# A change to a kernel

A Trainium2 kernel in Tile for eight cores. Each change is traced through the code before it is run; then its result is given, and at the end why.

## The inputs

From the reference program:

~~~python
D_MODEL = 1024
BATCH = 1
SEQ = 2048
DEPTH = 1
MIX_WIDTH = D_MODEL
ATTN_HEAD_DIM = 64
ATTN_WIDTH = MIX_WIDTH // 2
ATTN_HEADS = ATTN_WIDTH // ATTN_HEAD_DIM
ATTN_KV_HEADS = ATTN_HEADS // 4
ATTN_KV_WIDTH = ATTN_KV_HEADS * ATTN_HEAD_DIM
WINDOW = 128
ATTN_BLOCK = 128
HGRN_KEY_DIM = 128
HGRN_WIDTH = MIX_WIDTH - ATTN_WIDTH
HGRN_HEADS = HGRN_WIDTH // HGRN_KEY_DIM
HGRN_VAL_DIM = HGRN_WIDTH // HGRN_HEADS
HGRN_KEY_WIDTH = HGRN_HEADS * HGRN_KEY_DIM
CHUNK = 64
IN_SPLITS = (ATTN_WIDTH, ATTN_KV_WIDTH, ATTN_KV_WIDTH, HGRN_KEY_WIDTH, HGRN_KEY_WIDTH, HGRN_WIDTH, HGRN_WIDTH)
IN_COLS = sum(IN_SPLITS)
IN_OFFSETS = tuple(int(s) for s in np.cumsum(IN_SPLITS)[:-1])
D_FF = ((8 * D_MODEL) // 3 + 255) // 256 * 256
CONV_WIDTH = 3
N_MOD = 6
EPS = 1e-6
kernel_name = "hymba_style_swa_sink_hgrn2_convffn_adaln"
_drawn_inputs = setup_float32
def setup_float32(seed: int = 0) -> dict:
    key = jax.random.key(0)
    ks = jax.random.split(key, 18)
    f32 = jnp.float32
    def normal(k, shape, scale):
        return jax.random.normal(k, shape, f32) * scale
    def gain(k, shape):
        return 1.0 + 0.05 * jax.random.normal(k, shape, f32)
    return {
        "x": normal(ks[0], (BATCH, SEQ, D_MODEL), 1.0),
        "c": normal(ks[1], (BATCH, D_MODEL), 1.0),
        "ada_w": normal(ks[2], (DEPTH, D_MODEL, N_MOD * D_MODEL), 0.5 * D_MODEL ** -0.5),
        "ada_b": normal(ks[3], (DEPTH, N_MOD * D_MODEL), 0.02),
        "mix_norm_g": gain(ks[4], (DEPTH, D_MODEL)),
        "w_in": normal(ks[5], (DEPTH, D_MODEL, IN_COLS), D_MODEL ** -0.5),
        "b_in": normal(ks[6], (DEPTH, IN_COLS), 0.02),
        "attn_sinks": normal(ks[7], (DEPTH, ATTN_HEADS), 0.5),
        "attn_out_g": gain(ks[8], (DEPTH, ATTN_WIDTH)),
        "hgrn_lb_logits": normal(ks[9], (DEPTH + 1, HGRN_KEY_WIDTH), 0.5),
        "hgrn_out_g": gain(ks[10], (DEPTH, HGRN_WIDTH)),
        "w_out": normal(ks[11], (DEPTH, MIX_WIDTH, D_MODEL), MIX_WIDTH ** -0.5),
        "ffn_norm_g": gain(ks[12], (DEPTH, D_MODEL)),
        "w_up": normal(ks[13], (DEPTH, D_MODEL, 2 * D_FF), D_MODEL ** -0.5),
        "conv_w": normal(ks[14], (DEPTH, CONV_WIDTH, D_FF), CONV_WIDTH ** -0.5),
        "conv_b": normal(ks[15], (DEPTH, D_FF), 0.02),
        "w_down": normal(ks[16], (DEPTH, D_FF, D_MODEL), D_FF ** -0.5),
        "final_norm_g": gain(ks[17], (D_MODEL,)),
    }
def setup_float32(seed=0):
    import zlib
    import numpy as np
    out = dict(_drawn_inputs(seed))
    spreads = {}
    factors = {'mix_norm_g': 4.266,
     'b_in': 4.078,
     'attn_sinks': 200.0,
     'attn_out_g': 25.741,
     'hgrn_lb_logits': 8.0,
     'hgrn_out_g': 7.74,
     'ffn_norm_g': 4.108,
     'conv_b': 26.143}
    for name, (base, spread) in spreads.items():
        noise = np.random.default_rng([zlib.crc32(name.encode()), seed]).standard_normal(out[name].shape)
        drawn = base * np.exp(spread * noise) if base else spread * noise
        out[name] = __import__('jax').numpy.asarray(drawn.astype(out[name].dtype))
    for name, factor in factors.items():
        out[name] = (out[name] * factor).astype(out[name].dtype)
    return out
def setup_inputs():
    return {k: jnp.asarray(v).astype(jnp.bfloat16) for k, v in setup_float32(0).items()}
~~~

## The kernel

This version passes the check below. Parts that the changes do not touch are left out, as marked.

~~~python
import numpy as np
import concourse.bass as bass
import concourse.tile as tile
from concourse import mybir
from concourse.libnrt import PhysicalAddress, get_dma_mask_from_physical, logical_to_physical_core_id
A = mybir.AluOpType
AF = mybir.ActivationFunctionType
AX = mybir.AxisListType
BF = mybir.dt.bfloat16
F32 = mybir.dt.float32
U8 = mybir.dt.uint8
EPS = 1e-6
ALL = [list(range(8))]
# ... lines 14 to 16 left out
def _tables():
# ... lines 18 to 40 left out
    rb = np.zeros((8, 128, 128), np.float32)
# ... lines 42 to 48 left out
def kernel(tc, ins, outs):
# ... lines 50 to 54 left out
    rb_d = nc.inline_tensor(rb_np, name="rank_bf")
    x, out = ins["x"], outs[0]
    V, S, P, T, Q = nc.vector, nc.scalar, nc.gpsimd, nc.tensor, nc.sync
    def mm(o, l, r, st, sp, **k):
        return T.matmul(o, lhsT=l, rhs=r, start=st, stop=sp, **k)
    def dep(inst, on, sync=True):
        tc.add_manual_dep(inst.ins, on.ins.name, mybir.DependencyInfo(
            mybir.DependencyClass.Sync if sync else mybir.DependencyClass.NoSync, mybir.DependencyReason.DATA))
    with tc.sbuf_pool(name="main", bufs=1) as mp, tc.sbuf_pool(name="wts", bufs=9) as wp, \
# ... lines 64 to 68 left out
        def ps(tag, shape, dt=F32):
            return pp.tile(shape, dt, name="ps_" + tag, tag=tag)
        cb = mt([128, 1024], BF, "cb")
        ident, triT, pat, ones, perm = (cb[:, a:b] for a, b in ((0, 128), (128, 256), (256, 768), (768, 896), (896, 1024)))
        masks = mt([128, 576], U8, "masks")
        rt = mt([128, 16], F32, "rt")
        rb = mt([128, 128], BF, "rb")
        stA = mt([128, 128], BF, "stA")
        stB = mt([128, 128], BF, "stB")
        vA = mt([128, 102], F32, "vA")
        vB = mt([128, 88], F32, "vB")
        Gf = mt([128, 8], F32, "Gf")
        modT = mt([128, 48], F32, "modT")
        xs = mt([128, 3, 1024], BF, "xs")
        x1 = mt([128, 2, 1024], BF, "x1")
        fg = mt([128, 1024], BF, "fg")
        gbm = mt([128, 1024], BF, "gbm")
        gbf = mt([128, 1024], BF, "gbf")
        h2T = mt([128, 8, 258], BF, "h2T")
        vT = mt([128, 22, 256], BF, "vT")
        ccol = mt([128, 1], BF, "ccol")
        scol = mt([128, 1], BF, "scol")
        mym = mt([128, 16], F32, "mym")
        mym2 = mt([128, 36], F32, "mym2")
# ... lines 93 to 97 left out
        def rstd(o, ss, n):
            V.tensor_scalar(out=o, in0=ss, scalar1=1.0 / n, scalar2=EPS, op0=A.mult, op1=A.add)
            P.tensor_tensor(out=o, in0=o, in1=nhalf[:, 0:o.shape[1]], op=A.pow)
        loads = []
        def load(o, i):
            d = Q.dma_start(out=o, in_=i)
            if len(loads) >= 3:
                dep(d, loads[-3])
            loads.append(d)
            return d
        def load_w(wt, src):
            load(wt[:, 0:4, 0:src.shape[2]], src[:, 0:4, :])
            load(wt[:, 4:8, 0:src.shape[2]], src[:, 4:8, :])
        ada = ins["ada_w"][0]
        with tc.sbuf_pool(name="p1", bufs=1) as p1:
            def t1(shape, dt, name, **k):
                return p1.tile(shape, dt, name=name, **k)
            w_ada1 = wtile("w_ada1")[:].rearrange("p a b -> p (a b)")[:, 0:2048]
            S.dma_start(out=ccol[:], in_=ins["c"].rearrange("o p -> p o"))
            Q.dma_start(out=w_ada1, in_=ada[:, 0:2048])
            S.dma_start(out=cb[:], in_=cb_d[:, :])
            pid = Q.partition_id()
            xb = x[0].rearrange("(b p) d -> b p d", p=128)
            Q.dma_start(out=xs[:, 1:3, :], in_=xb[bass.ds(pid * 2, 2)].rearrange("b p d -> p b d"))
            Q.dma_start(out=xs[:, 0, :], in_=xb[bass.ds((pid * 2 + 15) % 16, 1)].rearrange("b p d -> p (b d)"))
            P.memset(stA[:], 0.0)
            P.memset(stB[:], 0.0)
            rows = lambda ap, c=128: ap.rearrange("o (r c) -> (o r) c", c=c)
            P.dma_start(out=stA[0:48, :], in_=rows(ins["ada_b"]))
# ... lines 127 to 132 stand in the diff
            P.memset(nhalf[:], -0.5)
            W1 = 2 * 257 + 1
            d1 = t1([128, W1], BF, "d1")
            V.memset(d1[:], 0.0)
            for j in range(3):
                V.memset(d1[:, 257 * j:257 * j + 1], 1.0)
            zw = t1([128, 512], BF, "zw")
            V.memset(zw[:], 0.0)
            def warm(n):
                for _ in range(n):
                    pw = ps("att", [128, 512])
                    mm(pw[:], zw[:, 0:128], zw[:], True, True)
            warm(8)
            S.activation(scol[:], ccol[:], AF.Silu)
            pm = ps("mm", [128, 48])
            for j in range(16):
                mm(pm[:, j:j + 1], w_ada1[:, j * 128:(j + 1) * 128], scol[:], True, True)
            gate0 = V.tensor_copy(mym[:], pm[:, 0:16])
            with tc.collective(replica_groups=ALL, shared_outs=[ev1[:]], sems=1) as cc:
# ... lines 152 to 161 stand in the diff
                    for hf in range(2):
                        d = load(w[n][:, :, hf * 256:hf * 256 + 256], win[:, :, c0 + hf * 256:c0 + hf * 256 + 256])
                        dep(d, gate0)
                else:
                    load_w(w[n], win[:, :, c0:c0 + cn])
                if n == "q":
# ... lines 168 to 180 stand in the diff
            for n in range(2):
                wt = wtile("w_out%d" % n)
                load_w(wt, wo[:, :, n * 512:(n + 1) * 512])
                wout.append(wt)
            load(stB[0:66, :], ins["conv_w"].rearrange("o t (r c) -> (o t r) c", c=128))
            load(stB[66:88, :], rows(ins["conv_b"]))
            load(fg[:], ins["final_norm_g"].rearrange("(o d) -> o d", o=1).to_broadcast([128, 1024]))
            wup = ins["w_up"][0].rearrange("(k p) c -> p k c", p=128)
            wdn = ins["w_down"][0].rearrange("(k p) c -> p k c", p=128)
            def load_up(base, nm):
                l = []
                for gi in range(6):
                    wt = wtile("w_%s%d" % (nm, gi))
                    n = 512 if gi < 5 else 256
                    load_w(wt, wup[:, :, base + gi * 512:base + gi * 512 + n])
                    l.append(wt)
                return l
            wv = load_up(2816, "v")
            Fp, Fv, tots, kraw, Ks, qraw, Qs, score = [], [], [], [], [], [], [], []
            for g in range(2):
                f = t1([128, W1], F32, "Fp%d" % g)
                V.memset(f[:], 0.0)
                Fp.append(f)
                Fv.append(f[:, 0:514].rearrange("p (h t) -> p h t", t=257)[:, :, 1:257])
# ... lines 205 to 207 left out
            def junkt():
                return t1([128, 1024], BF, "junk", bufs=2)
# ... lines 210 to 225 left out
            pst = ps("tp", [128, 128], BF)
# ... lines 227 to 234 left out
            hT = t1([128, 8, 384], BF, "hT")
            for kk in range(8):
                tp = ps(("tp", "lev", "att", "mm")[kk % 4], [128, 384])
# ... lines 238 to 252 left out
            own = slice(128, 384)
            def projT(wt, c0, src, o):
                for kk in range(8):
                    m = mm(o, wt[:, kk, c0:c0 + 128], hT[:, kk, src], kk == 0, kk == 7)
                return m
            with tc.manual_schedule(engines={mybir.EngineType.PE}):
                for g in range(2):
                    pf = ps("mm", [128, 2, 256])
# ... lines 261 to 274 left out
                mineS = t1([128, 584], BF, "mineS")
                evS = t1([128, 8, 584], BF, "evS")
                KST = t1([128, 2, 4, 128], BF, "KST")
                Dm = mym2[:, 32:36]
                vi = t1([128, 2, 512], BF, "vi")
                def qproj(g):
                    pq = ps("mm", [128, 2, 256])
                    qr = t1([128, 2, 256], BF, "qraw%d" % g)
                    for h2 in range(2):
                        h = g * 2 + h2
                        lastq = projT(w["q"], h * 128, own, pq[:, h2, :])
                    for h2 in range(2):
                        h = g * 2 + h2
                        S.activation(qr[:, h2, :], pq[:, h2, :], AF.Silu, bias=b_in(6 + h))
                    qraw.append(qr)
                    qs = t1([128, 2, 256], BF, "Qs%d" % g)
                    V.tensor_tensor(out=qs[:], in0=qr[:], in1=Fv[g], op=A.mult)
                    Qs.append(qs)
                    return lastq
                for g in range(2):
                    tl = [Fv[g]]
                    n = 128
                    for l in range(7):
                        pv = tl[-1].rearrange("p h (b two) -> p h b two", two=2)
                        dst = t1([128, 2, n], F32, "tot%d_%d" % (g, l))[:]
                        V.tensor_tensor(out=dst, in0=pv[:, :, :, 0], in1=pv[:, :, :, 1], op=A.mult)
                        tl.append(dst)
                        n //= 2
# ... lines 303 to 308 stand in the diff
                vd = t1([128, 2, 128], BF, "vd")
                sg = t1([128, 2, 512], BF, "sg")
                qaT = t1([128, 4, 256], BF, "qaT")
# ... lines 312 to 326 stand in the diff
                        if kk == 3:
                            yield
                    S.activation(kT[:], pka[:], AF.Identity, bias=b_in(4))
                    yield
                    pva = ps("mm", [128, 3, 128])
                    for i in range(3):
                        for kk in range(8):
                            mm(pva[:, i, :], hT[:, kk, i * 128:(i + 1) * 128], w["kv"][:, kk, 128:256], kk == 0, False)
                        mm(pva[:, i, :], ones[0:1, :], brow[:, 1024:1152], False, True)
                        if i == 1:
                            yield
                    S.copy(va[:], pva[:])
                    P.tensor_tensor(out=vd[:], in0=va[:, 1:3, :], in1=va[:, 0:2, :], op=A.subtract)
                    pk2 = ps("mm", [128, 384])
# ... lines 341 to 357 stand in the diff
                            mm(pg[:], hT[:, kk, 128 + b * 128:256 + b * 128], w["g"][:, kk, :], kk == 0, False)
                            if kk == 3:
                                yield
                        mm(pg[:], ones[0:1, :], brow[:, 512:1024], False, True)
                        tg = t1([128, 512], BF, "tg1", bufs=2)
                        S.activation(tg[:], pg[:], AF.Tanh, scale=0.5)
                        V.scalar_tensor_tensor(out=sg[:, b, :], in0=tg[:], scalar=1.0, in1=pg[:], op0=A.add, op1=A.mult)
                        yield
                filler = fill()
                def fl(n=1):
                    for _ in range(n):
                        next(filler, None)
                scX = t1([128, 4, 128], BF, "scX")
                def lev_diag(g):
                    pl = ps("lev", [128, 4, 128])
                    for h2 in range(2):
                        for b in range(2):
                            mm(pl[:, h2 * 2 + b, :], kraw[g][:, h2, b * 128:(b + 1) * 128], qraw[g][:, h2, b * 128:(b + 1) * 128], True, True)
                    V.copy_predicated(score[g][:], masks[:, 0:128].unsqueeze(1).to_broadcast([128, 4, 128]), pl[:])
                anchors = []
                def lev_step(l, g):
                    B = 1 << l
                    nb = 256 // (2 * B)
                    qv = Qs[g][:].rearrange("p h (n two b) -> p h n two b", two=2, b=B)
                    kv = Ks[g][:].rearrange("p h (n two b) -> p h n two b", two=2, b=B)
                    if l < 7:
                        hn = 64 // B
                        pl = ps("lev", [128, 4, 64])
# ... lines 386 to 398 left out
                        pl = ps("lev", [128, 2, 128])
# ... lines 400 to 409 left out
                mixT = t1([128, 8, 256], BF, "mixT")
# ... lines 411 to 418 left out
                def att_scores(b, cp):
# ... lines 420 to 438 left out
                def att_t(b):
                    d = A_[b]
                    pe, den, es, nm = d["pe"], d["den"], d["es"], d["nm"]
                    V.tensor_tensor(out=es[:], in0=sinkf[:], in1=nm[:], op=A.add)
                    S.activation(es[:], es[:], AF.Exp)
                    ptp = ps("tp", [128, 8, 128], BF)
                    for h in range(8):
                        T.transpose(ptp[:, h, :], pe[:, h, :], ident)
                    d["pT"] = pT = t1([128, 8, 128], BF, "pT", bufs=2)
                    d["pTc"] = pTc = t1([128, 8, 128], BF, "pTc", bufs=2)
                    S.copy(pT[:], ptp[:])
                    V.tensor_tensor(out=pTc[:], in0=pT[:], in1=triT.unsqueeze(1).to_broadcast([128, 8, 128]), op=A.mult)
                    V.tensor_tensor(out=den[:], in0=den[:], in1=es[:], op=A.add)
                    V.reciprocal(den[:], den[:])
                def att_pv(b):
                    d = A_[b]
                    pT, pTc, den = d["pT"], d["pTc"], d["den"]
                    po = ps("tp", [128, 8, 64])
                    for h in range(8):
                        kvh = h // 4
                        mm(po[:, h, :], pT[:, h, :], va[:, b, kvh * 64:kvh * 64 + 64], True, False)
                        mm(po[:, h, :], pTc[:, h, :], vd[:, b, kvh * 64:kvh * 64 + 64], False, True)
                    d["at"] = at = t1([128, 512], BF, "at", bufs=2)
                    V.tensor_tensor(out=at[:].rearrange("p (h d) -> p h d", d=64), in0=po[:], in1=den[:].unsqueeze(2).to_broadcast([128, 8, 64]), op=A.mult)
                    ssa = t1([128, 1], F32, "ssa", bufs=2)
                    S.activation(junkt()[:, 0:512], at[:], AF.Square, accum_out=ssa[:])
                    rstd(ssa[:], ssa[:], 512)
                    d["dga"] = dga = t1([128, 128], BF, "dga", bufs=2)
                    V.tensor_scalar(out=dga[:], in0=ident, scalar1=ssa[:], scalar2=None, op0=A.mult)
                def att_out(b):
                    d = A_[b]
                    pt = ps("tp", [128, 4, 128])
# ... lines 471 to 474 left out
                O_ = [dict(), dict()]
                def hg_o(b):
                    po = ps("att", [128, 4, 128])
                    for h in range(4):
                        mm(po[:, h, :], score[h // 2][:, (h % 2) * 2 + b, :], vi[:, b, h * 128:(h + 1) * 128], h == 0, False, skip_group_check=True)
                        if b == 1:
                            mm(po[:, h, :], scX[:, h, :], vi[:, 0, h * 128:(h + 1) * 128], False, False, skip_group_check=True)
                    for h in range(4):
                        mm(po[:, h, :], Qs[h // 2][:, h % 2, b * 128:(b + 1) * 128], Sin[:, h, :], False, h == 3, skip_group_check=True)
                    ssr = t1([128, 4], F32, "ssr", bufs=2)
                    for h in range(4):
                        S.activation(junkt()[:, 0:128], po[:, h, :], AF.Square, accum_out=ssr[:, h:h + 1])
                    rstd(ssr[:], ssr[:], 128)
                    rc = t1([128, 4, 128], BF, "rc", bufs=2)
                    for h in range(4):
                        V.scalar_tensor_tensor(out=rc[:, h, :], in0=po[:, h, :], scalar=ssr[:, h:h + 1], in1=sg[:, b, h * 128:(h + 1) * 128], op0=A.mult, op1=A.mult)
                    O_[b]["rc"] = rc
                def hg_t(b):
                    rc = O_[b]["rc"]
                    pt = ps("tp", [128, 4, 128], BF)
                    for h in range(4):
                        T.transpose(pt[:, h, :], rc[:, h, :], ident)
                    for h in range(4):
                        if h < 2:
                            S.activation(mixT[:, 4 + h, b * 128:(b + 1) * 128], pt[:, h, :], AF.Copy, scale=vA[:, 90 + h:91 + h])
                    V.tensor_tensor(out=mixT[:, 6:8, b * 128:(b + 1) * 128], in0=pt[:, 2:4, :], in1=vA[:, 92:94].unsqueeze(2).to_broadcast([128, 2, 128]), op=A.mult)
                def oprojA(b, n):
                    po = O_[b][n] = ps("lev" if b else "mm", [128, 512])
                    for kk in range(4):
                        mm(po[:], mixT[:, kk, b * 128:(b + 1) * 128], wout[n][:, kk, :], kk == 0, False)
                def oprojB(b, n):
                    if n == 0:
                        O_[b]["ss1"] = t1([128, 2], F32, "ss1", bufs=2)
                    ss1 = O_[b]["ss1"]
                    cs = slice(n * 512, n * 512 + 512)
                    po = O_[b][n]
                    for kk in range(4, 8):
                        mm(po[:], mixT[:, kk, b * 128:(b + 1) * 128], wout[n][:, kk, :], False, kk == 7)
                    mg = t1([128, 512], BF, "mg", bufs=2)
                    V.tensor_tensor(out=mg[:], in0=po[:], in1=gbm[:, cs], op=A.mult)
                    V.tensor_tensor(out=x1[:, b, cs], in0=mg[:], in1=xs[:, 1 + b, cs], op=A.add)
                    S.activation(junkt()[:, 0:512], x1[:, b, cs], AF.Square, accum_out=ss1[:, n:n + 1])
                    if n == 1:
                        rs1 = t1([128, 1], F32, "rs1", bufs=2)
                        V.tensor_tensor(out=rs1[:], in0=ss1[:, 0:1], in1=ss1[:, 1:2], op=A.add)
                        rstd(rs1[:], rs1[:], 1024)
                        O_[b]["dg1"] = dg1 = t1([128, 128], BF, "dg1", bufs=2)
                        V.tensor_scalar(out=dg1[:], in0=ident, scalar1=rs1[:], scalar2=None, op0=A.mult)
                def h2_t(b):
                    dg1 = O_[b]["dg1"]
                    for hf in range(2):
                        tp = ps("tp", [128, 4, 128])
                        for u in range(4):
                            kk = hf * 4 + u
                            mm(tp[:, u, :], x1[:, b, kk * 128:(kk + 1) * 128], dg1[:], True, True)
                        for u in range(4):
                            kk = hf * 4 + u
                            dst = h2T[:, kk, 2 + b * 128:130 + b * 128]
                            if hf:
                                S.activation(dst, tp[:, u, :], AF.Identity, bias=modT[:, 24 + kk:25 + kk], scale=Gf[:, kk:kk + 1])
                            else:
                                V.tensor_scalar(out=dst, in0=tp[:, u, :], scalar1=Gf[:, kk:kk + 1], scalar2=modT[:, 24 + kk:25 + kk], op0=A.mult, op1=A.add)
                def vgrp(b, jq):
                    nj = 4 if jq < 5 else 2
                    pv = ps("mm", [128, 4, 128])
                    for u in range(nj):
                        for kk in range(8):
                            mm(pv[:, u, :], wv[jq][:, kk, u * 128:u * 128 + 128], h2T[:, kk, 2 + b * 128:130 + b * 128], kk == 0, kk == 7)
                    dst = vT[:, jq * 4:jq * 4 + nj, b * 128:(b + 1) * 128]
                    if jq % 2:
# ... lines 545 to 587 stand in the diff
                    fl()
                    lev_step(3, 0)
                    fl()
                    lev_step(3, 1)
                    fl()
                    cc.wait_inc(cc.sems[0], inc, acquire=[evS[:]])
                fl()
                lev_step(4, 0)
                fl()
                lev_step(4, 1)
                fl()
                att_scores(0, 0)
                lev_step(5, 0)
# ... lines 601 to 606 stand in the diff
                V.tensor_tensor(out=modT[:, 16:48], in0=modT[:, 16:48], in1=vA[:, 16:48], op=A.add)
                V.scalar_tensor_tensor(out=Gf[:], in0=modT[:, 32:40], scalar=1.0, in1=vA[:, 56:64], op0=A.add, op1=A.mult)
                mtb = t1([128, 48], BF, "mtb")
                V.tensor_copy(mtb[:, 16:48], modT[:, 16:48])
                V.tensor_copy(mtb[:, 0:16], modT[:, 0:16])
                pst = ps("tp", [128, 128], BF)
# ... lines 613 to 625 stand in the diff
                P.memset(z1[:], 0.0)
                for j in range(5):
                    P.memset(z1[:, 8 * j:8 * j + 1], 1.0)
                Zv = Z[:, 0:32].rearrange("p (h j) -> p h j", j=8)[:, :, 1:8]
                Zj = Zv.rearrange("p h j -> p j h")
                V.scalar_tensor_tensor(out=Zj, in0=es2[:, 1:8, 32:36], scalar=-1.0, in1=rt[:, 1:8].unsqueeze(2).to_broadcast([128, 7, 4]), op0=A.add, op1=A.mult)
                V.tensor_scalar(out=Zv, in0=Zv, scalar1=1.0, scalar2=None, op0=A.add)
# ... lines 633 to 644 stand in the diff
                dgs = []
                for n in range(28):
                    dg = t1([128, 128], BF, "dgs", bufs=20)
                    wc = Ws[:, n // 7 * 8 + n % 7:n // 7 * 8 + n % 7 + 1]
                    if n % 4 == 2:
                        P.tensor_scalar(out=dg[:], in0=ident, scalar1=wc, scalar2=None, op0=A.mult)
                    elif n % 4 == 0:
                        S.activation(dg[:], ident, AF.Copy, scale=wc)
                    else:
                        V.tensor_scalar(out=dg[:], in0=ident, scalar1=wc, scalar2=None, op0=A.mult)
                    dgs.append(dg)
                for gt, c0 in ((gbm, 16),):
                    for q in range(2):
                        pgb = ps("lev", [128, 4, 128])
                        for u in range(4):
# ... lines 660 to 667 stand in the diff
                    for j in range(7):
                        mm(pSi[:, h, :], dgs[h * 7 + j][:], evS[:, j, h * 128:(h + 1) * 128], j == 0, j == 6)
# ... lines 670 to 676 stand in the diff
                hg_t(0)
                att_out(1)
                oprojB(0, 0)
                oprojB(0, 1)
                hg_t(1)
                oprojA(1, 0)
                oprojA(1, 1)
                h2_t(0)
                oprojB(1, 0)
                oprojB(1, 1)
                for gt, c0 in ((gbf, 40),):
                    for q in range(2):
                        pgb = ps("lev", [128, 4, 128])
                        for u in range(4):
                            r = c0 + q * 4 + u
                            mm(pgb[:, u, :], ident[0:48, r:r + 1].to_broadcast([48, 128]), modR[:], True, True)
                        (V.tensor_copy if q else S.copy)(gt[:, q * 512:(q + 1) * 512], pgb[:].rearrange("p a b -> p (a b)"))
                for jq in range(2):
                    vgrp(0, jq)
                h2_t(1)
                V.tensor_copy(hl[:].rearrange("p (k t) -> p k t", t=2), h2T[:, :, 256:258])
                with tc.collective(replica_groups=ALL, shared_outs=[evH[:]], sems=1) as cc:
                    inc = cc.remote_dma_broadcast_einops(evH[:], hl[:], remote_sem=cc.sems[0], repeat="R p f -> S p R f")
                    cc.wait_inc(cc.sems[0], inc, acquire=[evH[:]])
# ... lines 701 to 708 left out
        with tc.sbuf_pool(name="p2", bufs=1, reuse_waits="tile") as p2:
# ... lines 710 to 719 left out
            NP = 4
# ... lines 721 to 726 left out
                pu = ps("att" if j % 2 else "lev", [128, 258])
# ... lines 728 to 738 left out
            for b in range(2):
                ss2 = p2.tile([128, 2], F32, name="ss2", bufs=2)
                for n in range(2):
                    po = ps("tp", [128, 512])
                    for j in range(22):
                        mm(po[:], aT[:, j, b * 128:(b + 1) * 128], wd[j // 4][:, j % 4, n * 512:(n + 1) * 512], j == 0, j == 21)
                    cs = slice(n * 512, n * 512 + 512)
# ... lines 746 to 756 left out
                with tc.collective(replica_groups=ALL, shared_outs=rv + ([evF[:]] if b == 0 else []), sems=NP + 1 - b) as cc:
                    for arm in tc.SwitchCoreId([mybir.EngineType.Pool], n=128):
# ... lines 759 to 761 left out
                        cc.wait_entry_barrier(synchronizes=rv)
                        if rk != 0:
                            m = get_dma_mask_from_physical(int(arm) % 128, tgt)
                            for i in range(NP):
                                cc.remote_dma(recv[b][i][:, rk, :], ob[b][:, i * W:(i + 1) * W], remote_sem=cc.sems[i], pid=tp_.pnc, routing_id=tp_.rid, dma_engine_mask=m)
                            if b == 0:
                                inc = cc.remote_dma_broadcast_einops(evF[:], hl[:], remote_sem=cc.sems[NP], repeat="R p f -> S p R f")
                                cc.wait_inc(cc.sems[NP], inc, acquire=[evF[:]])
                        else:
# ... lines 771 to 774 left out
                            if b == 0:
                                inc = cc.remote_dma_broadcast_einops(evF[:], hl[:], remote_sem=cc.sems[NP], repeat="R p f -> S p R f")
                                cc.wait_inc(cc.sems[NP], inc, acquire=[evF[:]])
                            for i in range(NP):
                                P.tensor_copy(recv[b][i][:, 0, :], ob[b][:, i * W:(i + 1) * W])
                                cc.wait_inc(cc.sems[i], tot, acquire=[recv[b][i][:]])
                for i in range(NP):
                    Q.dma_start(out=outv[b][:, :, i * W:(i + 1) * W], in_=recv[b][i][:])
~~~

## The check

Each version is built for the chip and then run in the instruction-level simulator with its race detector on. The run must end, and the outputs must be finite and agree with the reference within bounds. A version can fail by a data race, a semaphore race, a deadlock, NaN or inf, wrong values, a read of memory that it has not written, or a refusal by the build. The simulator fills memory that was never written with NaN and refuses most reads of bytes that still belong to an earlier tile. Tile gives a tile its slot at its first write; tiles of one tag take their slots in the order in which the code first writes them, while other ready work may be reordered; a deadlock over slots is found when the kernel is built.

## Change 1, to the kernel above

~~~diff
--- before.py
+++ after.py
@@ -127,6 +127,8 @@
             P.dma_start(out=stA[48:56, :], in_=rows(ins["mix_norm_g"]))
             P.dma_start(out=stA[94:102, :], in_=rows(ins["hgrn_lb_logits"]))
             S.dma_start(out=stA[64:86, :], in_=rows(ins["b_in"]))
+            sink = t1([128, 8], BF, "sink")
+            brow = t1([1, 1152], BF, "brow")
             P.dma_start(out=stA[56:64, :], in_=rows(ins["ffn_norm_g"]))
             P.dma_start(out=stA[86:90, :], in_=rows(ins["attn_out_g"]))
             P.dma_start(out=stA[90:94, :], in_=rows(ins["hgrn_out_g"]))
@@ -152,10 +154,8 @@
                 inc = cc.remote_dma_broadcast_einops(ev1[:], mym[:], remote_sem=cc.sems[0], repeat="R p f -> S p R f")
                 cc.wait_inc(cc.sems[0], inc, acquire=[ev1[:]])
             win = ins["w_in"][0].rearrange("(k p) c -> p k c", p=128)
-            wcols = {"f": (1280, 512), "q": (768, 512), "i": (1792, 512), "kv": (512, 256), "qa": (0, 512), "g": (2304, 512)}
+            wcols = {"f": (1280, 512), "q": (768, 512), "kv": (512, 256), "qa": (0, 512), "i": (1792, 512), "g": (2304, 512)}
             w = {}
-            sink = t1([128, 8], BF, "sink")
-            brow = t1([1, 1152], BF, "brow")
             for n, (c0, cn) in wcols.items():
                 w[n] = wtile("w_" + n)
                 if n == "f":
@@ -168,13 +168,13 @@
                     load(masks[:], masks_d[:, :])
                     load(brow[:, 0:1024], ins["b_in"][:, 1792:2816])
                     load(brow[:, 1024:1152], ins["b_in"][:, 640:768])
+                if n == "kv":
+                    load(sink[:], ins["attn_sinks"][:, :].to_broadcast([128, 8]))
+                    load(rb[:], rb_d[bass.ds(pid, 1)].rearrange("a p f -> p (a f)"))
                 if n == "i":
                     w_ada2 = wtile("w_ada2")[:].rearrange("p a b -> p (a b)")
                     load(w_ada2[:, 0:2048], ada[:, 2048:4096])
                     load(w_ada2[:, 2048:4096], ada[:, 4096:6144])
-                if n == "qa":
-                    load(rb[:], rb_d[bass.ds(pid, 1)].rearrange("a p f -> p (a f)"))
-                    load(sink[:], ins["attn_sinks"][:, :].to_broadcast([128, 8]))
             load(rt[:], rt_d[bass.ds(pid, 1)].rearrange("a p f -> p (a f)"))
             wout = []
             wo = ins["w_out"][0].rearrange("(k p) c -> p k c", p=128)
@@ -303,6 +303,9 @@
                     tots.append(tl)
                 qproj(0)
                 qproj(1)
+                ex0 = t1([128, 1], F32, "ex0")
+                S.activation(ex0[:], qraw[1][:, 1, 255:256], AF.Tanh)
+                S.activation(ex0[:], ex0[:], AF.Exp)
                 kT = t1([128, 384], BF, "kT")
                 kT2 = t1([128, 384], BF, "kT2")
                 va = t1([128, 3, 128], BF, "va")
@@ -312,15 +315,6 @@
                 bq = t1([128, 4], F32, "bq")
                 P.tensor_scalar(out=bq[:], in0=vA[:, 64:68], scalar1=0.125, scalar2=None, op0=A.mult)
                 def fill():
-                    for b in range(2):
-                        pi = ps("mm", [128, 512])
-                        for kk in range(8):
-                            mm(pi[:], hT[:, kk, 128 + b * 128:256 + b * 128], w["i"][:, kk, :], kk == 0, False)
-                            if kk == 3:
-                                yield
-                        mm(pi[:], ones[0:1, :], brow[:, 0:512], False, True)
-                        S.copy(vi[:, b, :], pi[:])
-                        yield
                     pka = ps("mm", [128, 384])
                     for kk in range(8):
                         mm(pka[:], w["kv"][:, kk, 0:128], hT[:, kk, :], kk == 0, kk == 7)
@@ -341,17 +335,35 @@
                     mm(pk2[:], perm, kT[:], True, True)
                     S.copy(kT2[:], pk2[:])
                     yield
-                    for g in range(2):
-                        pq = ps("mm", [128, 2, 256])
-                        for h2 in range(2):
-                            ch = g * 2 + h2
-                            projT(w["qa"], ch * 128, own, pq[:, h2, :])
-                            if h2 == 0:
+                    pq = ps("mm", [128, 2, 256])
+                    for h2 in range(2):
+                        ch = 0 + h2
+                        projT(w["qa"], ch * 128, own, pq[:, h2, :])
+                        if h2 == 0:
+                            yield
+                    for h2 in range(2):
+                        ch = 0 + h2
+                        S.activation(qaT[:, ch, :], pq[:, h2, :], AF.Identity, bias=bq[:, ch:ch + 1], scale=0.125)
+                    yield
+                    for b in range(2):
+                        pi = ps("mm", [128, 512])
+                        for kk in range(8):
+                            mm(pi[:], hT[:, kk, 128 + b * 128:256 + b * 128], w["i"][:, kk, :], kk == 0, False)
+                            if kk == 3:
                                 yield
-                        for h2 in range(2):
-                            ch = g * 2 + h2
-                            S.activation(qaT[:, ch, :], pq[:, h2, :], AF.Identity, bias=bq[:, ch:ch + 1], scale=0.125)
+                        mm(pi[:], ones[0:1, :], brow[:, 0:512], False, True)
+                        S.copy(vi[:, b, :], pi[:])
                         yield
+                    pq = ps("mm", [128, 2, 256])
+                    for h2 in range(2):
+                        ch = 2 + h2
+                        projT(w["qa"], ch * 128, own, pq[:, h2, :])
+                        if h2 == 0:
+                            yield
+                    for h2 in range(2):
+                        ch = 2 + h2
+                        S.activation(qaT[:, ch, :], pq[:, h2, :], AF.Identity, bias=bq[:, ch:ch + 1], scale=0.125)
+                    yield
                     for b in range(2):
                         pg = ps("mm", [128, 512])
                         for kk in range(8):
@@ -545,43 +557,92 @@
                         S.copy(dst, pv[:, 0:nj, :])
                     else:
                         V.tensor_copy(dst, pv[:, 0:nj, :])
+                O_ = [dict(), dict()]
+                def hg_o(b):
+                    po = ps("att", [128, 4, 128])
+                    for h in range(4):
+                        mm(po[:, h, :], score[h // 2][:, (h % 2) * 2 + b, :], vi[:, b, h * 128:(h + 1) * 128], h == 0, False, skip_group_check=True)
+                        if b == 1:
+                            mm(po[:, h, :], scX[:, h, :], vi[:, 0, h * 128:(h + 1) * 128], False, False, skip_group_check=True)
+                    for h in range(4):
+                        mm(po[:, h, :], Qs[h // 2][:, h % 2, b * 128:(b + 1) * 128], Sin[:, h, :], False, h == 3, skip_group_check=True)
+                    ssr = t1([128, 4], F32, "ssr", bufs=2)
+                    for h in range(4):
+                        S.activation(junkt()[:, 0:128], po[:, h, :], AF.Square, accum_out=ssr[:, h:h + 1])
+                    rstd(ssr[:], ssr[:], 128)
+                    rc = t1([128, 4, 128], BF, "rc", bufs=2)
+                    for h in range(4):
+                        V.scalar_tensor_tensor(out=rc[:, h, :], in0=po[:, h, :], scalar=ssr[:, h:h + 1], in1=sg[:, b, h * 128:(h + 1) * 128], op0=A.mult, op1=A.mult)
+                    O_[b]["rc"] = rc
+                def hg_t(b):
+                    rc = O_[b]["rc"]
+                    pt = ps("tp", [128, 4, 128], BF)
+                    for h in range(4):
+                        T.transpose(pt[:, h, :], rc[:, h, :], ident)
+                    for h in range(4):
+                        if h < 2:
+                            S.activation(mixT[:, 4 + h, b * 128:(b + 1) * 128], pt[:, h, :], AF.Copy, scale=vA[:, 90 + h:91 + h])
+                    V.tensor_tensor(out=mixT[:, 6:8, b * 128:(b + 1) * 128], in0=pt[:, 2:4, :], in1=vA[:, 92:94].unsqueeze(2).to_broadcast([128, 2, 128]), op=A.mult)
+                def oprojA(b, n):
+                    po = O_[b][n] = ps("lev" if b else "mm", [128, 512])
+                    for kk in range(4):
+                        mm(po[:], mixT[:, kk, b * 128:(b + 1) * 128], wout[n][:, kk, :], kk == 0, False)
+                def oprojB(b, n):
+                    if n == 0:
+                        O_[b]["ss1"] = t1([128, 2], F32, "ss1", bufs=2)
+                    ss1 = O_[b]["ss1"]
+                    cs = slice(n * 512, n * 512 + 512)
+                    po = O_[b][n]
+                    for kk in range(4, 8):
+                        mm(po[:], mixT[:, kk, b * 128:(b + 1) * 128], wout[n][:, kk, :], False, kk == 7)
+                    mg = t1([128, 512], BF, "mg", bufs=2)
+                    V.tensor_tensor(out=mg[:], in0=po[:], in1=gbm[:, cs], op=A.mult)
+                    V.tensor_tensor(out=x1[:, b, cs], in0=mg[:], in1=xs[:, 1 + b, cs], op=A.add)
+                    S.activation(junkt()[:, 0:512], x1[:, b, cs], AF.Square, accum_out=ss1[:, n:n + 1])
+                    if n == 1:
+                        rs1 = t1([128, 1], F32, "rs1", bufs=2)
+                        V.tensor_tensor(out=rs1[:], in0=ss1[:, 0:1], in1=ss1[:, 1:2], op=A.add)
+                        rstd(rs1[:], rs1[:], 1024)
+                        O_[b]["dg1"] = dg1 = t1([128, 128], BF, "dg1", bufs=2)
+                        V.tensor_scalar(out=dg1[:], in0=ident, scalar1=rs1[:], scalar2=None, op0=A.mult)
+                def h2_t(b):
+                    dg1 = O_[b]["dg1"]
+                    for hf in range(2):
+                        tp = ps("tp", [128, 4, 128])
+                        for u in range(4):
+                            kk = hf * 4 + u
+                            mm(tp[:, u, :], x1[:, b, kk * 128:(kk + 1) * 128], dg1[:], True, True)
+                        for u in range(4):
+                            kk = hf * 4 + u
+                            dst = h2T[:, kk, 2 + b * 128:130 + b * 128]
+                            if hf:
+                                S.activation(dst, tp[:, u, :], AF.Identity, bias=modT[:, 24 + kk:25 + kk], scale=Gf[:, kk:kk + 1])
+                            else:
+                                V.tensor_scalar(out=dst, in0=tp[:, u, :], scalar1=Gf[:, kk:kk + 1], scalar2=modT[:, 24 + kk:25 + kk], op0=A.mult, op1=A.add)
+                def vgrp(b, jq):
+                    nj = 4 if jq < 5 else 2
+                    pv = ps("mm", [128, 4, 128])
+                    for u in range(nj):
+                        for kk in range(8):
+                            mm(pv[:, u, :], wv[jq][:, kk, u * 128:u * 128 + 128], h2T[:, kk, 2 + b * 128:130 + b * 128], kk == 0, kk == 7)
+                    dst = vT[:, jq * 4:jq * 4 + nj, b * 128:(b + 1) * 128]
+                    if jq % 2:
+                        S.copy(dst, pv[:, 0:nj, :])
+                    else:
+                        V.tensor_copy(dst, pv[:, 0:nj, :])
                 lev_diag(0)
                 fl()
                 lev_diag(1)
                 fl()
-                KE = []
-                for g in range(2):
-                    e = t1([128, W1], F32, "E", bufs=2)
-                    V.tensor_tensor_scan(out=e[:, 0:514][:, ::-1], data0=Fp[g][:, 1:515][:, ::-1], data1=d1[:, 1:515][:, ::-1], initial=0.0, op0=A.mult, op1=A.add)
-                    ke = t1([128, 2, 256], BF, "KE%d" % g)
-                    V.tensor_tensor(out=ke[:], in0=kraw[g][:], in1=e[:, 0:514].rearrange("p (h t) -> p h t", t=257)[:, :, 1:257], op=A.mult)
-                    V.tensor_copy(mym2[:, 32 + g * 2:34 + g * 2].unsqueeze(2), e[:, 0:514].rearrange("p (h t) -> p h t", t=257)[:, :, 0:1])
-                    KE.append(ke)
                 lev_step(0, 0)
                 fl()
                 lev_step(0, 1)
                 fl()
                 lev_step(1, 0)
-                pm2 = ps("mm", [128, 32])
-                for j in range(32):
-                    m2 = mm(pm2[:, j:j + 1], w_ada2[:, j * 128:(j + 1) * 128], scol[:], True, True)
-                S.copy(mym2[:, 0:32], pm2[:])
-                V.tensor_copy(mineS[:, 512:548], mym2[:])
-                V.tensor_tensor(out=mineS[:, 548:584], in0=mym2[:], in1=mineS[:, 512:548], op=A.subtract)
                 lev_step(1, 1)
-                pk = ps("tp", [128, 2, 4, 128], BF)
-                for h in range(4):
-                    for b in range(2):
-                        T.transpose(pk[:, b, h, :], KE[h // 2][:, h % 2, b * 128:(b + 1) * 128], ident)
-                V.tensor_copy(KST[:], pk[:])
                 fl()
                 lev_step(2, 0)
                 fl()
-                pS = ps("tp", [128, 4, 128])
-                for h in range(4):
-                    for b in range(2):
-                        mm(pS[:, h, :], KST[:, b, h, :], vi[:, b, h * 128:(h + 1) * 128], b == 0, b == 1)
-                S.copy(mineS[:, 0:512], pS[:].rearrange("p h v -> p (h v)"))
                 with tc.collective(replica_groups=ALL, shared_outs=[evS[:]], sems=1) as cc:
                     inc = cc.remote_dma_broadcast_einops(evS[:], mineS[:], remote_sem=cc.sems[0], repeat="R p f -> S p R f")
                     lev_step(2, 1)
@@ -601,6 +662,87 @@
                 fl()
                 lev_step(5, 1)
                 att_scores(1, 0)
+                lev_step(6, 0)
+                fl()
+                lev_step(6, 1)
+                att_scores(0, 1)
+                fl()
+                lev_step(7, 0)
+                lev_step(7, 1)
+                fl()
+                att_scores(1, 1)
+                fl()
+                att_t(0)
+                fl()
+                fl()
+                lev_diag(0)
+                fl()
+                lev_diag(1)
+                fl()
+                lev_step(0, 0)
+                fl()
+                lev_step(0, 1)
+                fl()
+                lev_step(1, 0)
+                fl()
+                lev_step(1, 1)
+                fl()
+                KE = []
+                for g in range(2):
+                    e = t1([128, W1], F32, "E", bufs=2)
+                    V.tensor_tensor_scan(out=e[:, 0:514][:, ::-1], data0=Fp[g][:, 1:515][:, ::-1], data1=d1[:, 1:515][:, ::-1], initial=0.0, op0=A.mult, op1=A.add)
+                    ke = t1([128, 2, 256], BF, "KE%d" % g)
+                    V.tensor_tensor(out=ke[:], in0=kraw[g][:], in1=e[:, 0:514].rearrange("p (h t) -> p h t", t=257)[:, :, 1:257], op=A.mult)
+                    V.tensor_copy(mym2[:, 32 + g * 2:34 + g * 2].unsqueeze(2), e[:, 0:514].rearrange("p (h t) -> p h t", t=257)[:, :, 0:1])
+                    KE.append(ke)
+                lev_step(2, 0)
+                att_scores(0, 0)
+                fl()
+                lev_step(2, 1)
+                fl()
+                att_scores(1, 0)
+                lev_step(3, 0)
+                fl()
+                lev_step(3, 1)
+                fl()
+                pm2 = ps("mm", [128, 32])
+                for j in range(32):
+                    m2 = mm(pm2[:, j:j + 1], w_ada2[:, j * 128:(j + 1) * 128], scol[:], True, True)
+                S.copy(mym2[:, 0:32], pm2[:])
+                V.tensor_copy(mineS[:, 512:548], mym2[:])
+                V.tensor_tensor(out=mineS[:, 548:584], in0=mym2[:], in1=mineS[:, 512:548], op=A.subtract)
+                lev_step(4, 0)
+                pk = ps("tp", [128, 2, 4, 128], BF)
+                for h in range(4):
+                    for b in range(2):
+                        T.transpose(pk[:, b, h, :], KE[h // 2][:, h % 2, b * 128:(b + 1) * 128], ident)
+                V.tensor_copy(KST[:], pk[:])
+                fl()
+                lev_step(4, 1)
+                fl()
+                pS = ps("tp", [128, 4, 128])
+                for h in range(4):
+                    for b in range(2):
+                        mm(pS[:, h, :], KST[:, b, h, :], vi[:, b, h * 128:(h + 1) * 128], b == 0, b == 1)
+                S.copy(mineS[:, 0:512], pS[:].rearrange("p h v -> p (h v)"))
+                with tc.collective(replica_groups=ALL, shared_outs=[evS[:]], sems=1) as cc:
+                    inc = cc.remote_dma_broadcast_einops(evS[:], mineS[:], remote_sem=cc.sems[0], repeat="R p f -> S p R f")
+                    lev_step(5, 0)
+                    att_scores(0, 1)
+                    fl()
+                    lev_step(5, 1)
+                    fl()
+                    att_scores(1, 1)
+                    lev_step(6, 0)
+                    fl()
+                    lev_step(6, 1)
+                    att_t(0)
+                    fl()
+                    lev_step(7, 0)
+                    lev_step(7, 1)
+                    cc.wait_inc(cc.sems[0], inc, acquire=[evS[:]])
+                att_pv(0)
+                att_t(1)
                 es2 = t1([128, 8, 36], F32, "es2")
                 V.tensor_tensor(out=es2[:], in0=evS[:, :, 512:548], in1=evS[:, :, 548:584], op=A.add)
                 V.tensor_reduce(modT[:, 16:48], es2[:, :, 0:32].rearrange("p r c -> p c r"), AX.X, A.add)
@@ -613,13 +755,6 @@
                 T.transpose(pst[0:48, :], mtb[:], ident)
                 modR = t1([48, 128], BF, "modR")
                 S.copy(modR[:], pst[0:48, :])
-                lev_step(6, 0)
-                fl()
-                lev_step(6, 1)
-                att_scores(0, 1)
-                fl()
-                lev_step(7, 0)
-                lev_step(7, 1)
                 Z = t1([128, 33], F32, "Z")
                 z1 = t1([128, 33], F32, "z1")
                 P.memset(Z[:], 0.0)
@@ -633,12 +768,6 @@
                 Ws = t1([128, 32], F32, "Ws")
                 V.tensor_tensor_scan(out=Ws[:, ::-1], data0=Z[:, 1:33][:, ::-1], data1=z1[:, 1:33][:, ::-1], initial=0.0, op0=A.mult, op1=A.add)
                 V.tensor_tensor(out=Ws[:].rearrange("p (h j) -> p h j", j=8), in0=Ws[:].rearrange("p (h j) -> p h j", j=8), in1=rt[:, 0:8].unsqueeze(1).to_broadcast([128, 4, 8]), op=A.mult)
-                fl()
-                att_scores(1, 1)
-                fl()
-                att_t(0)
-                fl()
-                fl()
                 pst = ps("tp", [128, 128], BF)
                 T.transpose(pst[:, 0:88], stB[0:88, :], ident[0:88, 0:88])
                 S.copy(vB[:], pst[:, 0:88])
@@ -660,8 +789,7 @@
                             r = c0 + q * 4 + u
                             mm(pgb[:, u, :], ident[0:48, r:r + 1].to_broadcast([48, 128]), modR[:], True, True)
                         (V.tensor_copy if q else S.copy)(gt[:, q * 512:(q + 1) * 512], pgb[:].rearrange("p a b -> p (a b)"))
-                att_pv(0)
-                att_t(1)
+                att_pv(1)
                 pSi = ps("lev", [128, 4, 128])
                 Sin = t1([128, 4, 128], BF, "Sin")
                 for h in range(4):
@@ -670,7 +798,6 @@
                 S.copy(Sin[:], pSi[:])
                 hg_o(0)
                 att_out(0)
-                att_pv(1)
                 hg_o(1)
                 oprojA(0, 0)
                 oprojA(0, 1)
~~~

### Trace

1. The hunks, in order.
 - Hunk 1 moves the `t1` calls for `sink` and `brow` up among the small DMAs.
 - Hunk 2 reorders `wcols` to f, q, kv, qa, i, g, and drops the old `sink`/`brow` calls.
 - Hunk 3 moves the `sink` and `rb` loads under `n == "kv"`.
 - Hunk 4 adds `ex0`, [128,1] F32, with two activations.
 - Hunks 5 and 6 reorder `fill()`: kv, first qa pair, i, second qa pair, g (tag `mm`).
 - Hunk 7 inserts second definitions of `O_`, `hg_o`, `hg_t`, `oprojA`, `oprojB`, `h2_t` and `vgrp`. It removes the KE loop, `pm2`, the mineS writes, `pk` and `pS` from the first level sequence. The collective after `lev_step(2, 0)` stays.
 - Hunk 8 adds the rest of the first sequence, then a second full one that contains KE, `pm2`, mineS, `pk`, `pS` and a second collective on `evS`, then `att_pv(0)` and `att_t(1)`.
 - Hunks 9 to 12 remove the later `lev_step(6, ...)`, `att_scores(1, 1)` and `att_t(0)`, and place `att_pv(1)` ahead of `pSi`.

2. Are `sink` and `brow` still filled before use? `brow` is loaded under `n == "q"`, and `sink` under `n == "kv"`, both after their `t1` calls. `rb` and `sink` keep their sources. The names exist before the loop, so the loads find them.

3. Does the `wts` ring of 9 still turn over? The first nine are w_ada1, f, q, kv, qa, i, w_ada2, g and w_out0. `w_out1` takes the slot of w_ada1, whose last reader is the `pm` loop, before the level work. Then v0 to v5 reuse the slots of f, q, kv, i, qa and g. The last reader of w_ada2 is `pm2`, now in the second sequence, and the first reader of `wv` is `vgrp(0, 0)`, far behind it on PE. The queue of loads can stall on a held slot, but nothing ahead of `pm2` needs v5. The `stB` and `fg` loads stand before the `wv` loads, so the stall does not hold them. No cycle shows in the printed lines.

4. `ex0`: the input is `qraw[1][:, 1, 255:256]`, written by `qproj(1)` just above. The second activation reads what the first wrote, in place, and Tile orders them. It is four bytes of SBUF per partition before padding, and its value goes nowhere. Legal for ScalarE.

5. Does `fill()` produce `qaT` before the scores read it? The yields are counted as follows: 1 in pka, 2 after kT, 3 in pva, 4 after kT2, 5 and 6 for the first qa pair, 7 to 10 for i (b=0, 1), 11 and 12 for the second qa pair, 13 to 16 for g.
 The `fl()` calls before the first `att_scores(0, 0)` are: after diag 0, diag 1, step 0/0 and step 0/1, four; after step 1/1, five; after step 2/0, six; after step 2/1, 3/0 and 3/1, nine; after the wait, ten; after 4/0 and 4/1, twelve. The twelfth resume runs up to yield 12, where all four `qaT` columns have been written. The count is met exactly. The body of `att_scores` is left out.

6. Are `vi` and `sg` ready for their readers? `pS` now stands in the second sequence, when the filler is past yield 10, which covers `vi`. More than 17 `fl()` calls precede `hg_o`, so `sg` is written as well.

7. The second definitions in hunk 7: `O_` is rebound to two empty dicts, and no `O_` entry was made before. The new functions close over the new `O_`, and `Sin` is looked up at call time, after `pSi`. The text of each is the same as before. Nothing is lost.

8. What does repeating the levels do? `lev_diag` writes `score[g]` under a mask from `kraw` and `qraw`, which have not changed, so the printed part gives the same numbers twice. The `lev_step` remainder is left out. `att_t(0)` runs twice, with `pT` allocated three times in a ring of 2. The first `pT` has no reader after its own `pTc`, so the third can take its slot.

9. Now the collective that was left behind in the first sequence. After hunk 7 the order is:
 `lev_step(2, 0)`, `fl()`, `with tc.collective(... shared_outs=[evS[:]], sems=1) as cc:`, `inc = cc.remote_dma_broadcast_einops(evS[:], mineS[:], ...)`.
 Who has written `mineS` by then? It is made by `mineS = t1([128, 584], BF, "mineS")`, and that call writes nothing. Its writers are `V.tensor_copy(mineS[:, 512:548], mym2[:])`, `V.tensor_tensor(out=mineS[:, 548:584], ...)` and `S.copy(mineS[:, 0:512], pS[:]...)`. The diff removes all three above this `with` and adds each only in the second sequence, after `lev_step(3, 1)` and `lev_step(4, 1)`. Lines 275 to 308, as far as printed, hold no memset of `mineS`.

10. Could Tile carry those later writes in front of the broadcast? Dependencies follow the order in which the code is traced. The broadcast is traced first, so the later writes are write-after-read against it and must come after. Nor can another name supply the bytes: `p1` gives `mineS` its own tag. The source is [128, 584] BF, 1168 bytes on each partition, with none of them written. This holds on all eight cores and on every schedule.

11. Which form does the failure take? The tile receives its slot at its first write, and here a read precedes any write. The bytes are either never-written memory (NaN in the simulator) or bytes of an earlier tile, and the access is a read of unwritten memory in both cases. Would NaN in an output come first? `evS` from the first round is overwritten by the second collective before `es2` and `pSi` read it, so NaN need not reach an output. The read itself is the fault. A smaller possibility is that the builder, with a reader of a tile that has no slot, stops with a scheduling cycle or a refusal.

12. Remaining places. The second collective on `evS` is preceded by writes of all of `mineS`: columns 0:512, 512:548 and 548:584. `mym2[:, 32:36]` is written by the KE loop, and 0:32 by `S.copy` from `pm2`, both before the copy. `att_pv(1)` before `pSi` uses `pT` of `att_t(1)`, which is traced earlier. `modR` is still written before the `pgb` loop. No second fault appears there.

13. Weighing. The read in step 9 is certain on every schedule and is traced ahead of everything in the second sequence. The forecast is that the version fails, first by the first `remote_dma_broadcast_einops` reading `mineS`, which nothing has written. A build-time stop over the slotless tile is the less likely form. The doubled sequence has the look of a move left half done, since the second pass contains KE, `pm2`, mineS, `pk` and `pS`, so it is not a timing stub.

Verdict before the run: it reads memory that it has not written, or goes out of bounds (chance of passing: 3 in 100).

### Result

The version read memory that it had not written, or went out of bounds.

~~~text
concourse.bass_interp.WorkerFailure: Worker process crashed during simulation: 2 (exit code 1)
Worker 2 raised RuntimeError: Attempt to read data for sbuf tensor mineS_446 (id: 80) accessed memory that's uninitialized
~~~

## Trying a fix

Step 9 found this fault: "mineS_446" on worker 2 is the `mineS` broadcast by the collective left in the first sequence. The repair removes that whole stale sequence, because its broadcast has no payload and its `lev_step` calls likely rescale `Qs` and `Ks` twice.

~~~diff
--- before.py
+++ after.py
@@ -640,49 +640,4 @@
                 fl()
                 lev_step(1, 0)
-                lev_step(1, 1)
-                fl()
-                lev_step(2, 0)
-                fl()
-                with tc.collective(replica_groups=ALL, shared_outs=[evS[:]], sems=1) as cc:
-                    inc = cc.remote_dma_broadcast_einops(evS[:], mineS[:], remote_sem=cc.sems[0], repeat="R p f -> S p R f")
-                    lev_step(2, 1)
-                    fl()
-                    lev_step(3, 0)
-                    fl()
-                    lev_step(3, 1)
-                    fl()
-                    cc.wait_inc(cc.sems[0], inc, acquire=[evS[:]])
-                fl()
-                lev_step(4, 0)
-                fl()
-                lev_step(4, 1)
-                fl()
-                att_scores(0, 0)
-                lev_step(5, 0)
-                fl()
-                lev_step(5, 1)
-                att_scores(1, 0)
-                lev_step(6, 0)
-                fl()
-                lev_step(6, 1)
-                att_scores(0, 1)
-                fl()
-                lev_step(7, 0)
-                lev_step(7, 1)
-                fl()
-                att_scores(1, 1)
-                fl()
-                att_t(0)
-                fl()
-                fl()
-                lev_diag(0)
-                fl()
-                lev_diag(1)
-                fl()
-                lev_step(0, 0)
-                fl()
-                lev_step(0, 1)
-                fl()
-                lev_step(1, 0)
                 fl()
                 lev_step(1, 1)
~~~

The only remaining `evS` broadcast follows writes to columns 0:512, 512:548 and 548:584 of `mineS`. The filler counts must now hold alone: six `fl()` calls before `att_scores(0, 0)` complete the first qa pair, twelve before `pS` complete `vi` and the second pair, and sixteen complete `sg`. The body of `att_scores` is left out; reading only pair `cp` is likely. PSUM ring order is the residual risk, so a pass is probable. Chance of passing: 88 in 100.

The patched version passed the check.

The pass confirms that the broadcast left after its writes serves both readers of `evS`, and that six `fl()` calls suffice before `att_scores(0, 0)`. It was run in the simulator, not on a chip. It bears out one guess at left-out lines in part: `att_scores(0, 0)` and `att_scores(1, 0)` are traced before the second qa pair is written, so a read of that pair there would have been refused as unwritten memory. It does not test the other guess, that `lev_step` rescales `Qs` and `Ks`. The patch cures the fault and keeps the later schedule. The doubled definitions from `O_` to `vgrp` remain and could go.

## Why change 1 failed

The rule is that most reads of a tile need an earlier traced write of the bytes read. It comes from the stated check, and the `t1` call is not such a write. Before the change, all three writers stood ahead of the one broadcast, which has `repeat=` and so is a push of each core's own source.

A chip has no such check and would send leftover bytes. The second collective refills `evS` before `es2` and `pSi`, its only printed readers, so the harm of this read is likely to the checker alone. That rests on the order between the two rounds of pushes (not run).

The trace in hindsight. Step 9 decided it, and step 10 rightly closed the escape through reordering. Recounted for the failing version: 584 columns of BF are 1168 bytes, twelve `fl()` calls precede the first `att_scores(0, 0)`, the filler has sixteen yields, and the first nine weight tiles end with w_out0. The result settles step 11's doubt: the simulator stopped at the read, so neither a scheduling cycle nor a refusal came first. Steps 5 and 8 lean on the left-out bodies of `att_scores` and `lev_step`. A changed result from a second pass of `lev_step` would have stayed hidden behind this stop; the patched version runs the levels once, so its pass leaves that open. Step 12 named no second fault, and the patched version passes with the lines it examined.

To carry over. When a diff moves a computation and its send later and the old block is edited instead of deleted, check each send that remains in the old place: list the writers of its source buffer and confirm that those still standing before it cover every byte that it sends.
